# A change to a kernel

A Trainium2 kernel in raw Bass. Each change is traced through the code before it is run; then its result is given, and at the end why.

## The inputs

From the reference program:

~~~python
D_MODEL = 1024
BATCH = 1
SEQ = 512
DEPTH = 1
MIX_WIDTH = D_MODEL
CONV_WIDTH = MIX_WIDTH // 2
CONV_GROUPS = 8
CONV_K = 3
RET_WIDTH = MIX_WIDTH - CONV_WIDTH
RET_HEADS = 4
RET_HEAD_DIM = RET_WIDTH // RET_HEADS
RET_CHUNK = 128
ROPE_BASE = 10000.0
D_FF = 4 * D_MODEL
NORM_EPS = 1e-6
IN_COLS = 3 * CONV_WIDTH + 4 * RET_WIDTH
HEAD_DIM = 64
N_FOX_HEADS = 8
N_DSA_HEADS = 8
N_IDX_HEADS = 4
IDX_DIM = 64
TOPK_MAX = 256
Q_BLOCK = 128
N_BUCKETS = 32
MAX_DISTANCE = 128
D_FF_2 = 4 * D_MODEL
EPS = 1e-6
FOX_W = N_FOX_HEADS * HEAD_DIM
DSA_W = N_DSA_HEADS * HEAD_DIM
SPLIT_SIZES = [
    FOX_W, FOX_W, FOX_W,
    N_FOX_HEADS,
    DSA_W, DSA_W, DSA_W,
    N_IDX_HEADS * IDX_DIM,
    IDX_DIM,
    N_IDX_HEADS,
    D_MODEL, D_MODEL,
]
D_IN = int(sum(SPLIT_SIZES))
SPLIT_POINTS = [int(v) for v in np.cumsum(SPLIT_SIZES)[:-1]]
_drawn_inputs = setup_inputs
def setup_inputs(seed=0):
    out = dict(first_inputs(seed))
    for name, value in second_inputs(seed + 1).items():
        if name != "x":
            out[name + "_2"] = value
    return out
def setup_inputs(seed=0):
    import zlib
    import numpy as np
    out = dict(_drawn_inputs(seed))
    spreads = {}
    factors = {'ret_norm_g': 2.887,
     'g_norm1_2': 5.156,
     'b_forget_2': 7.234,
     'g_norm2_2': 3.928,
     'g_final_2': 2.906}
    for name, (base, spread) in spreads.items():
        noise = np.random.default_rng([zlib.crc32(name.encode()), seed]).standard_normal(out[name].shape)
        drawn = base * np.exp(spread * noise) if base else spread * noise
        out[name] = __import__('jax').numpy.asarray(drawn.astype(out[name].dtype))
    for name, factor in factors.items():
        out[name] = (out[name] * factor).astype(out[name].dtype)
    return out
~~~

## The kernel

This version passes the check below. Parts that the changes do not touch are left out, as marked.

~~~python
from contextlib import ExitStack
import concourse.bass as bass
import numpy as np
from concourse import mybir
F32 = mybir.dt.float32
F32R = mybir.dt.float32r
BF16 = mybir.dt.bfloat16
ALU = mybir.AluOpType
ACT = mybir.ActivationFunctionType
P = 128
T = 512
NT = T // P
D = 1024
KC = D // P
QW = D // 2
NQ = QW // P
DFF = 4 * D
NF = DFF // D
HEADS = 8
HD = 64
# ... lines 21 to 24 left out
AHEAD = 2
BUCKETS = 32
NREL = T + P
MASKED = -3.0e38
TAKEN = -3.4e38
SA, SB, TR, OU = 4, 5, 6, 7
TURNS = (TR, 3)
LOOK = 4
KEYROW = (NT - 1) * P
# ... lines 34 to 41 left out
VAT = {}
# ... lines 43 to 56 left out
TAT = {}
# ... lines 58 to 63 left out
def tables():
# ... lines 65 to 73 left out
    half = P // 2
# ... lines 75 to 83 left out
def selection_plan(counts):
    rounds = [(i, n) for i in range(1, NT) for n in range(TOPK // 8)]
    assert sum(counts) == len(rounds)
    return [[rounds.pop(0) for _ in range(c)] for c in counts]
def before(name):
    return KC * NORMS.index(name)
# ... lines 90 to 97 left out
    def __init__(self, before, n, k, dmas=()):
# ... lines 99 to 108 left out
def build(nc, tab, x, norm1_g, w_in, conv_w, conv_norm_g, ret_norm_g, w_out, norm2_g, w_up, w_down,
# ... lines 110 to 119 left out
    st_mlp = Stage(st_out, NF * 4, 4)
# ... lines 121 to 129 left out
    st_mlp2 = Stage(st_out2, NF * 4, 4)
    bias_rows = nc.dram_tensor("bias_rows", [HEADS, P, NREL], F32).ap()
    forget_rows = nc.dram_tensor("forget_rows", [HEADS, T], F32).ap()
    gate_vec = nc.dram_tensor("gate_vec", [D], F32).ap()
    ctx = ExitStack()
    with ctx:
        def sb(name, shape, dt=F32, where=ctx):
            return where.enter_context(nc.sbuf_tensor(name, shape, dt))
        sems = {}
        def sem(name):
            if name not in sems:
                sems[name] = ctx.enter_context(nc.semaphore(name))
            return sems[name]
        xres = sb("xres", [P, KC, T])
        u_hi, u_lo = sb("u_hi", [P, KC, T], F32R), sb("u_lo", [P, KC, T], F32R)
# ... lines 145 to 154 left out
        ident = small[:, TAT["ident"]:TAT["ident"] + P]
        group64 = small[:, TAT["group64"]:TAT["group64"] + P]
        identb, causalb = sb("identb", [P, P], BF16), sb("causalb", [P, P], BF16)
        ones = sb("ones", [P, P])
# ... lines 159 to 165 left out
        rowsum, rinv, mneg = sb("rowsum", [P, 8]), sb("rinv", [P, 8]), sb("mneg", [P, 8])
# ... lines 167 to 173 left out
        nsq = sb("nsq", [P, 2, T])
        nrs = sb("nrs", [P, T])
# ... lines 176 to 201 left out
        adaw = sb("adaw", [P, 2, 6 * D // 4], where=one)
# ... lines 203 to 229 left out
        last = ExitStack()
# ... lines 231 to 233 left out
        ps = ctx.enter_context(nc.psum_tensor("ps", [P, 8, T], F32))
# ... lines 235 to 245 left out
        def _(sp):
            def load(st, s, i, *pairs):
                sp.wait_ge(raw_ready[s], st.raws[s])
                wait(sp, lo_ready[s], st.turn(s, i))
                dst = raw[:, s, :].rearrange("p (k m) -> p k m", k=KC)
# ... lines 251 to 285 left out
            for name, n in VECS[1:]:
                src = rows[name]
                if name == "conv_w":
                    src = src.rearrange("t (j p) -> (t j) p", p=P)
                elif name == "c_2":
                    src = src.rearrange("a (j p) -> (a j) p", p=P)
                else:
                    src = src.rearrange("(j p) -> j p", p=P)
# ... lines 294 to 311 left out
            def ada_load(q, d, i, b):
                sp.wait_ge(sem(f"ada_used{b}"), q * 4 + 2 * d + i + 1)
                src = w_ada_2.rearrange("(q k p) n -> q k p n", q=NF, p=P)[
# ... lines 315 to 324 left out
            def quarter(q, last=False):
# ... lines 326 to 332 left out
                for i in range(2):
                    for s in range(4):
                        src = w_down.rearrange("(q k p) n -> q p k n", q=NF, p=P)[
# ... lines 336 to 359 left out
            def tab_load(p):
                if p >= 2:
                    sp.wait_ge(sem("att_logit"), 8 * (p - 1))
                dst = tab2[:, 2 * (p % 2):2 * (p % 2) + 2, :]
                if p < NQ:
                    src = bass.AP(forget_rows.tensor, 2 * p * T, [[0, P], [T, 2], [1, T]])
                else:
                    src = bass.AP(bias_rows.tensor, P - 1 + 2 * (p - NQ) * P * NREL,
                                  [[NREL - 1, P], [P * NREL, 2], [1, T]])
                sp.dma_start(dst, src).then_inc(sem("tab_in"), 16)
# ... lines 370 to 395 left out
            for dst, src in ((gate_row, gate_vec), (gfin_row, g_final_2)):
                sp.dma_start(dst[:], bass.AP(src.tensor, src.offset, [[0, P], [1, D]])).then_inc(sem("rows_in"), 16)
            with sp.Fori(0, NF) as q:
# ... lines 399 to 401 left out
                with sp.Fori(0, 2) as r:
                    for s in range(4):
                        src = w_mlp2_2.rearrange("(q k p) n -> q p k n", q=NF, p=P)[
# ... lines 405 to 415 left out
        def _(pool):
            for s in range(1, SLOTS):
                pool.sem_inc(lo_ready[s], 1)
            pool.memset(ones[:], 1.0).then_inc(sem("const"), 1)
            pool.memset(epsc[:], EPS).then_inc(sem("const"), 1)
# ... lines 421 to 424 left out
            for half in range(2):
                c = slice(half * NQ * P, (half + 1) * NQ * P)
                pool.wait_ge(hi_ready[0], half + 1)
# ... lines 428 to 430 left out
            for st in (st_ret, st_conv, st_out, st_mlp, st_idx, st_val, st_att, st_bra, st_out2, st_mlp2):
# ... lines 432 to 434 left out
                elif st.n == 1:
                    for s in range(st.k):
                        if st is st_idx and s == 2:
                            pool.wait_ge(sem("norm_u"), before("n3") + KC)
# ... lines 439 to 444 left out
        def _(pe):
            def unit(st, s, i, r_hi, r_lo, chunk_ready=None, part=(0, KC), cols=P, ks=range(KC), bank=None,
                     opens=True, closes=True):
# ... lines 448 to 470 left out
            def both_sums():
                pe.wait_ge(sem("total_f"), KC)
                pe.wait_ge(sem("total"), sums_before("n3") + KC)
                for i in range(NT):
                    t = slice(i * P, (i + 1) * P)
                    pe.matmul(ps[:, TR, 2 * i:2 * i + 1], nt[:, 1, t], ones[:, 0:1], start=(i == 0), stop=False)
                    pe.matmul(ps[:, TR, 2 * i + 1:2 * i + 2], nt[:, 2, t], ones[:, 0:1], start=False, stop=False)
                pe.wait_ge(sem("norm_sq"), sums_before("n3") + KC)
                pe.wait_ge(sem("squares"), 4)
                for i in range(NT):
                    last = pe.matmul(ps[:, TR, 2 * i:2 * i + 2], nsq[:, (KC - 1) % 2, i * P:(i + 1) * P], gones[:],
                                     start=False, stop=(i == NT - 1))
                last.then_inc(sem("norm_sum"), 1)
            def roots_turned(half):
                bank, src, done = ((SA, nrs, "norm_rinv"), (3, nsq[:, 0, :], "rinv_f"))[half]
                for i in range(NT):
                    t = slice(i * P, (i + 1) * P)
                    pe.wait_ge(sem("roots_spread"), NT * (1 + half) + i + 1)
                    last = pe.transpose(ps[:, bank, t], src[:, t], ident)
                last.then_inc(sem(done), 1)
            def two_units(st, i, r_hi, r_lo, chunk_ready, ks=range(KC), part=(0, KC), lag=0):
                for step in range(part[0], part[1] + lag):
                    for s in range(2):
                        n = step - lag * s
                        if part[0] <= n < part[1]:
                            unit(st, s, i, r_hi, r_lo, chunk_ready if s == 0 else None, part=(n, n + 1), ks=ks,
                                 opens=(n == 0), closes=(n == KC - 1))
            for s in range(SLOTS):
                pe.sem_inc(used[s], 1)
# ... lines 500 to 506 stand in the diff
            def turn_chunks(c):
                pe.wait_ge(sem(f"x_in{c}"), 16)
                for m in (2 * c, 2 * c + 1):
                    if m == NT - 1:
# ... lines 511 to 516 stand in the diff
            def bias_rows_made():
                pe.wait_ge(sem("bias_in"), 32)
                pe.matmul(ps[0:HEADS, SB, :], rbias[:], oneh[:, 0:T], start=True, stop=True)
                pe.matmul(ps[0:HEADS, OU, 0:P], rbias[:], oneh[:, T:NREL], start=True, stop=True
                          ).then_inc(sem("brow_done"), 1)
                pe.wait_ge(sem("vrow_in"), 16 * (len(VECS) - 1))
                pe.transpose(ps[:, OU, P:P + NVEC], vrow[:], ident[0:NVEC, 0:NVEC]).then_inc(sem("brow_done"), 1)
            def ret_scores(p):
                pe.wait_ge(sem("qk_ready"), 2 * p + 2)
                for b in range(NT):
                    pe.matmul(ps[:, SA + b, 0:T - b * P], kf[:, b * P:(b + 1) * P], qf[:, b * P:T],
# ... lines 528 to 561 left out
            def rv_first():
                pe.wait_ge(hi_ready[0], 1)
                pe.wait_ge(sem("norm_hi"), before("n1") + 1)
# ... lines 565 to 568 left out
                pe.wait_ge(sem("norm_u"), before("n1") + 1)
# ... lines 570 to 576 left out
            for k in range(1, KC - 2):
                pe.wait_ge(lo_ready[k // 2], st_rv.turn(k // 2, 0) + 1)
                pe.wait_ge(sem("norm_u"), before("n1") + k + 1)
# ... lines 580 to 586 left out
            pe.wait_ge(sem("norm_u"), before("n1") + KC)
# ... lines 588 to 591 left out
            pe.wait_ge(sem("x_ready"), KC)
            pe.wait_ge(sem("roots_spread"), NT)
# ... lines 594 to 635 left out
            def mlp_up(st, norm, q, i, between=None):
                two_units(st, q * 4 + i, u_hi, u_lo, lambda k: pe.wait_ge(sem("norm_u"), before(norm) + k + 1))
# ... lines 638 to 651 left out
            mlp_up(st_mlp, "n2", 0, 0, lambda: square_sum("n2"))
            mlp_up(st_mlp, "n2", 0, 1)
            with pe.Fori(0, 2) as i:
                mlp_down(st_mlp, "mlp", 0, i)
            mlp_parts(st_mlp, "mlp", "n2", 1, NF - 1)
            with pe.Fori(0, 2) as i:
                mlp_up(st_mlp, "n2", NF - 1, i)
            mlp_down(st_mlp, "mlp", NF - 1, 0)
            def ada_rows(n, at, opens=True, closes=True):
                for g in range(4):
                    j = 4 * n + g
                    last = pe.matmul(ps[32 * g:32 * g + 32, SB, :], pick[:, 32 - at:64 - at], acc[:, j * QW:(j + 1) * QW],
                                     start=opens, stop=closes)
                if closes:
                    last.then_inc(sem("ada_sum"), 1)
# ... lines 667 to 673 stand in the diff
            ada_rows(0, 0)
            for s in range(4):
# ... lines 676 to 686 stand in the diff
                for k in range(KC):
                    c = slice(k * P, (k + 1) * P)
                    pe.wait_ge(sem("norm_hi"), before("n3") + k + 1)
                    for s in range(2):
# ... lines 691 to 698 left out
                        pe.wait_ge(sem("ada_ready"), 1)
                    pe.matmul(ps[:, OU, :], w_hi[:, 2, c], u_hi[:, k, :], start=(k == 0), stop=False)
                    pe.wait_ge(sem("norm_u"), before("n3") + k + 1)
                    for s in range(2):
# ... lines 703 to 709 stand in the diff
                for k in range(KC):
                    last = pe.matmul(ps[:, OU, :], w_lo[:, 2, k * P:(k + 1) * P], u_hi[:, k, :], start=False, stop=(k == KC - 1))
                last.then_inc(used[2], 1)
            def two_units_early(st, i, name):
                for k in range(KC):
                    c = slice(k * P, (k + 1) * P)
                    pe.wait_ge(sem("norm_hi"), before(name) + k + 1)
# ... lines 717 to 722 left out
                    pe.wait_ge(sem("norm_u"), before(name) + k + 1)
                    for s in range(2):
                        last = pe.matmul(ps[:, s, :], w_hi[:, s, c], u_lo[:, k, :], start=False, stop=(k == KC - 1))
# ... lines 726 to 745 left out
            def s_step(p, n):
# ... lines 747 to 752 left out
                bank, at = SA + hh, 2 * (p % 2) + hh
# ... lines 754 to 769 left out
            def pv(p, i):
# ... lines 771 to 774 left out
                for j in range(i + 1):
                    for hh in range(2):
                        b = HD * hh
                        at = j * KEYROW + i * P
# ... lines 779 to 874 left out
            def turn_row(bank, i, c):
                for m in range(4):
                    last = pe.transpose(ps[:, bank, m * P:(m + 1) * P], xres[:, 4 * c + m, i * P:(i + 1) * P], ident)
                last.then_inc(sem("x_turned"), 1)
# ... lines 879 to 888 left out
            def down_rows(q, r):
                n = q * 4 + 2 + r
                for s in range(SLOTS):
                    pe.wait_ge(lo_ready[s], st_mlp2.turn(s, n) + 1)
# ... lines 893 to 902 left out
                    if s < SLOTS - 1:
                        for kk in range(2):
                            hidden(kk)
                            for i in range(NT):
                                if s == 0 and kk == 0:
                                    pe.wait_ge(bank_free[i], st_mlp2.turn(i, n))
# ... lines 909 to 915 left out
            def last_down_rows():
# ... lines 917 to 923 left out
                for k in range(KC // 2):
                    pe.wait_ge(lo_ready[k // 2], st_mlp2.turn(k // 2, n) + 1)
                    for i in range(NT):
                        if k == 0:
                            pe.wait_ge(bank_free[i], st_mlp2.turn(i, n))
# ... lines 929 to 931 left out
                for i in range(NT - 1):
                    for k in range(KC // 2, KC):
                        if i == 0:
                            pe.wait_ge(lo_ready[k // 2], st_mlp2.turn(k // 2, n) + 1)
# ... lines 936 to 963 left out
        def _(act):
            def cast(st, s, i):
# ... lines 966 to 970 left out
                act.activation(w_hi[:, s, :], raw[:, s, :], ACT.Copy).then_inc(hi_ready[s], 1)
            def ahead(st, s, i):
                t = s + AHEAD
                if t >= st.k:
                    t, i = t - st.k, i + 1
                cast(st, t, i)
            def fetch_sqrt():
                act.activation(spare[:], epsc[:], ACT.Sqrt)
            def square(name, m, x_sem, x0, n=None):
                n = m if n is None else n
                act.wait_ge(sem(x_sem), x0 + m + 1)
                wait(act, sem("total"), sums_before(name) + m)
                act.activation(nsq[:, n % 2:n % 2 + 1, :], xres[:, ds(m, 1), :], ACT.Square
                               ).then_inc(sem("norm_sq"), 1)
            def row_copy(n, bank, i, c):
                act.wait_ge(sem("x_turned"), KC + n + 1)
                act.activation(xrow[:, i, c * QW:(c + 1) * QW], ps[:, bank, :], ACT.Copy).then_inc(sem("xrow_ready"), 1)
            def ada_row_copy(half):
                act.wait_ge(sem("ada_sum"), 2 * half + 1)
                act.activation(adaw[:, half, 0:QW], ps[:, SB, :], ACT.Copy).then_inc(sem("arow_ready"), 1)
            def norm(name, shift):
                if name == "n3":
                    act.wait_ge(sem("both_sums"), 2)
# ... lines 994 to 999 stand in the diff
                                   ).then_inc(sem("norm_root"), 1)
                    for m in range(KC):
                        if m in (0, 1):
                            row_copy(m, (SB, TR)[m], m, 0)
                        act.wait_ge(sem("norm_t"), KC * SHIFTED.index(name) + m + 1)
                        act.activation(u_hi[:, m, :], xg[:, m, :], ACT.Copy).then_inc(sem("norm_hi"), 1)
                        if 2 <= m <= 4:
                            row_copy(m, (OU, 2, 3)[m - 2], (2, 0, 1)[m - 2], (0, 1, 1)[m - 2])
                    return
                for m in range(KC):
# ... lines 1010 to 1017 stand in the diff
            act.dma_start(vrow[0:KC, :], norm1_g.rearrange("(j p) -> j p", p=P)).then_inc(sem("gain_in"), 16)
            act.dma_start(small[:, P:SMALL], tab[:, P:SMALL]).then_inc(sem("small_in"), 16)
            act.wait_ge(sem("const"), 2)
            fetch_sqrt()
            def first_half(half):
                c = slice(half * QW, (half + 1) * QW)
                act.wait_ge(*((sem("w_first"), 16) if half == 0 else (raw_ready[0], 16)))
                act.activation(w_hi[:, 0, c], raw[:, 0, c], ACT.Copy).then_inc(hi_ready[0], 1)
            def value_evac(st, r, i0=0, i1=NT):
                for i in range(i0, i1):
                    if i < NT - 1:
                        act.wait_ge(sem("values"), (NT - 1) * r + i + 1)
                    else:
                        act.wait_ge(used[SLOTS - 1], st.turn(SLOTS - 1, 0 if st is st_rv else r - 1) + 1)
                    if st is st_rv:
                        act.activation(vtok[:, i, :], ps[:, i, :], ACT.Copy, scale=rootc[:, i:i + 1]).then_inc(bank_free[i], 1)
                    else:
                        act.activation(vtoks[:, r - 1, i, :], ps[:, i, :], ACT.Copy).then_inc(bank_free[i], 1)
# ... lines 1036 to 1043 stand in the diff
                if m % 2 and m // 2 + 1 < SLOTS:
                    cast(st_rv, m // 2 + 1, 0)
            cast(st_ret, 0, 0)
            for c in range(NT):
# ... lines 1048 to 1051 left out
            act.wait_ge(sem("const"), 2)
            act.wait_ge(sem("x_squared"), NT)
            act.activation(rootc[:], rootc[:], ACT.Sqrt, bias=epsc[:, 0:1], scale=1.0 / D
# ... lines 1055 to 1061 left out
            act.activation(r1[:], ps[:, SA, :], ACT.Copy).then_inc(sem("r1_ready"), 1)
            act.wait_ge(sem("brow_done"), 1)
            act.activation(fbrow[:, 0:T], ps[0:HEADS, SB, :], ACT.Copy, scale=HD ** 0.5).then_inc(sem("brow_read"), 1)
            act.wait_ge(sem("brow_done"), 2)
            act.activation(fbrow[:, T:NREL], ps[0:HEADS, OU, 0:P], ACT.Copy, scale=HD ** 0.5).then_inc(sem("brow_read"), 1)
            act.activation(vec[:, KC:NVEC], ps[:, OU, P + KC:P + NVEC], ACT.Copy).then_inc(sem("vec_ready"), 1)
# ... lines 1068 to 1077 left out
            def ret_hi(p):
                act.wait_ge(sem("ret_y"), p + 1)
                act.activation(y_hi[:, ds(NQ + p, 1), :], nt[:, 1:2, :], ACT.Copy).then_inc(sem("ret_hi"), 1)
# ... lines 1081 to 1097 left out
            def csq(j):
                act.wait_ge(sem("ycv_done"), j + 1)
                wait(act, sem("conv_sum"), j)
                act.activation(nsq[:, 1, :], ycv[:], ACT.Square).then_inc(sem("csq_ready"), 1)
# ... lines 1102 to 1105 left out
            def conv_hi(p):
                act.wait_ge(sem("conv_t"), p + 1)
                act.activation(y_hi[:, ds(p, 1), :], nt[:, 0:1, :], ACT.Copy).then_inc(sem("conv_hi"), 1)
# ... lines 1109 to 1126 left out
            for i in range(KC // 4):
                for s in range(4):
# ... lines 1129 to 1133 left out
                    act.activation(u_hi[:, ds(i * 4 + s, 1), :], xres[:, ds(i * 4 + s, 1), :], ACT.Copy,
                                   scale=vec[:, ds(VAT["norm2_g"] + i * 4 + s, 1)]).then_inc(sem("norm_hi"), 1)
                    square("n2", i * 4 + s, "x_mixed", 0, s)
            def mlp(st, name, next_norm):
                def up(q, i, behind=None):
                    for s in range(4):
                        ahead(st, s, q * 4 + i)
# ... lines 1141 to 1145 left out
                        act.activation(nsq[:, s % 2, :], ps[:, s, :], ACT.Relu).then_inc(bank_free[s], 1)
                        act.wait_ge(bank_free[s], st.turn(s, q * 4 + i) + 1)
                        act.activation(y_hi[:, ds(i * 4 + s, 1), :], nsq[:, s % 2:s % 2 + 1, :], ACT.Square
                                       ).then_inc(sem("mlp_hi"), 1)
                        if behind:
                            behind(s)
# ... lines 1152 to 1158 stand in the diff
                            if m == 4:
# ... lines 1160 to 1165 stand in the diff
                        for n, bank, i, c in ((5, SB, 3, 0), (6, TR, 2, 1), (7, OU, 3, 1)):
                            row_copy(n, bank, i, c)
                def row_square(i):
                    if i == 0:
# ... lines 1170 to 1173 left out
                if st is st_mlp2:
# ... lines 1175 to 1200 left out
            act.activation(rfin[:], ps[:, 3, :], ACT.Copy).then_inc(sem("root_f"), 1)
            for s in range(2):
                ahead(st_idx, s + 1, 0)
            for s in range(2):
                act.wait_ge(used[s], st_idx.turn(s, 0) + 1)
                act.activation(qi[:, s, P:T], ps[:, s, P:T], ACT.Copy).then_inc(bank_free[s], 1)
            act.wait_ge(used[2], st_idx.turn(2, 0) + 1)
            act.activation(fw[0:HD, :], ps[HD:P, OU, :], ACT.Copy).then_inc(sem("fw_ready"), 1)
            act.activation(ki[0:HD, :], ps[0:HD, OU, :], ACT.Copy).then_inc(sem("ki_ready"), 1)
            act.activation(ki[HD:P, :], ps[0:HD, OU, :], ACT.Copy).then_inc(sem("ki_ready"), 1)
# ... lines 1211 to 1217 left out
            act.activation(nt[0:HEADS, 1, :], nt[0:HEADS, 1, :], ACT.Exp, scale=-1.0).then_inc(sem("fgate_act"), 1)
# ... lines 1219 to 1221 left out
            def relu(n):
# ... lines 1223 to 1226 left out
                act.activation(nsq[:, n % 2, 0:(i + 1) * P], ps[:, SA + n % 2, 0:(i + 1) * P], ACT.Relu,
                               scale=HD ** -0.5).then_inc(sem("relu_ready"), 1)
            def q_hi(g, dup):
                at = 2 * (g % 2)
                if not dup:
                    act.wait_ge(used[0], st_att.turn(0, g) + 1)
                    act.activation(q_up[0:HD, at, :], ps[0:HD, 0, :], ACT.Copy).then_inc(sem("q_hi"), 1)
                    act.activation(q_up[HD:P, at + 1, :], ps[HD:P, 0, :], ACT.Copy).then_inc(sem("q_hi"), 1)
                else:
                    act.activation(q_up[HD:P, at, :], ps[0:HD, 0, :], ACT.Copy).then_inc(sem("q_hi"), 1)
                    act.activation(q_up[0:HD, at + 1, :], ps[HD:P, 0, :], ACT.Copy).then_inc(sem("q_hi"), 1)
            def k_hi(g):
                at = 2 * (g % 2)
                act.wait_ge(used[1], st_att.turn(1, g) + 1)
                act.activation(k_both[0:HD, at, :], ps[0:HD, 1, :], ACT.Copy).then_inc(sem("k_hi"), 1)
                act.activation(k_both[HD:P, at + 1, :], ps[HD:P, 1, :], ACT.Copy).then_inc(sem("k_hi"), 1)
# ... lines 1243 to 1257 left out
            def y_evac(p):
                act.wait_ge(sem("att_o"), NT * (p + 1))
                act.activation(y_hi[:, ds(p, 1), :], ps[:, OU:OU + 1, :], ACT.Copy).then_inc(sem("att_hi"), 1)
# ... lines 1261 to 1293 left out
            def gate_copy(s):
                act.wait_ge(used[s], st_bra.turn(s, 0) + 1)
                act.activation(gates[:, s, :], ps[:, s, :], ACT.Copy).then_inc(bank_free[s], 1)
# ... lines 1297 to 1382 left out
            def quarter_square(h, dst):
                act.wait_ge(sem("mlp_x"), x_done + 2 * NT + 1 + h)
                c = slice(QW + h * QW // 2, QW + (h + 1) * QW // 2)
                act.activation(sqout[:, c], xrow[:, NT - 1, c], ACT.Square, accum_out=dst).then_inc(sem("row_squares"), 1)
# ... lines 1387 to 1413 left out
        def _(dve):
# ... lines 1415 to 1418 left out
            def add_square(name, m, n=None):
# ... lines 1420 to 1422 left out
                sq = nsq[:, n % 2, :]
# ... lines 1424 to 1430 left out
            def norm(name, gain, shift):
                if name == "n3":
                    dve.wait_ge(sem("norm_sum"), NORMS.index(name))
                    f, g = ps[:, TR, 0:2 * NT:2], ps[:, TR, 1:2 * NT:2]
                    dve.tensor_scalar(mneg[:, 0:NT], f, EPS / D, EPS * EPS, ALU.mult, ALU.add
                                      ).then_inc(sem("both_sums"), 1)
                    dve.wait_ge(sem("both_sums"), 1)
                    dve.scalar_tensor_tensor(mneg[:, 0:NT], g, 1.0 / D, mneg[:, 0:NT], ALU.mult, ALU.add
# ... lines 1439 to 1451 stand in the diff
                    dve.wait_ge(sem("norm_hi"), before(name) + m + 1)
                    if name == "n3":
                        dve.scalar_tensor_tensor(u_lo[:, m, :], nt[:, m % 3, :], ada[:, shift + m:shift + m + 1],
                                                 u_hi[:, m, :], ALU.add, ALU.subtract).then_inc(sem("norm_u"), 1)
                    else:
                        dve.tensor_tensor(u_lo[:, m, :], xg[:, m, :], u_hi[:, m, :], ALU.subtract
                                          ).then_inc(sem("norm_u"), 1)
                for m in range(KC):
                    if m >= 3:
                        dve.wait_ge(sem("norm_u"), before(name) + m - 2)
                    if name == "n3":
                        dve.scalar_tensor_tensor(nt[:, m % 3, :], xres[:, m, :], gain(m), ps[:, SA, :], ALU.mult, ALU.mult
                                                 ).then_inc(sem("norm_t"), 1)
                    else:
# ... lines 1466 to 1468 left out
                        dve.scalar_tensor_tensor(xg[:, m, :], nrs[:], ada[:, shift + m:shift + m + 1], xg[:, m, :],
# ... lines 1470 to 1473 left out
            def col(name):
                return lambda m: vec[:, VAT[name] + m:VAT[name] + m + 1]
# ... lines 1476 to 1479 left out
            dve.sem_inc(sem("acc_done"), 1)
            dve.wait_ge(sem("gain_in"), 32)
            dve.tensor_copy(identb[:], ident).then_inc(sem("masks"), 1)
            dve.memset(prod[:, 0:2], 0.0).then_inc(sem("masks"), 1)
# ... lines 1484 to 1499 stand in the diff
            dve.reciprocal(rootc[:], rootc[:]).then_inc(sem("norm_rinv"), 1)
            dve.wait_ge(sem("norm_rinv"), 1)
            dve.wait_ge(sem("const"), 2)
            for i in range(NT):
                dve.tensor_scalar(osb[:, i * P:(i + 1) * P], ones[:], rootc[:, i:i + 1], None, ALU.mult
                                  ).then_inc(sem("roots_spread"), 1)
# ... lines 1506 to 1511 left out
            def rotate(s, j, dst):
# ... lines 1513 to 1517 left out
                dve.tensor_tensor(dst[:], ps[:, s, :], cosr, ALU.mult).then_inc(bank_free[s], 1)
                dve.wait_ge(sem("swapped"), 4 * j + 2 * s + 2)
                dve.wait_ge(bank_free[s], st_ret.turn(s, j) + 1)
                dve.tensor_tensor(dst[:], dst[:], nt[:, 2, :], ALU.add).then_inc(sem("rotated"), 1)
# ... lines 1522 to 1529 left out
            def ret_scale(p):
                dve.wait_ge(sem("ret_root"), p + 1)
                dve.reciprocal(mneg[:, 0:NT], rinv[:, 0:NT]).then_inc(sem("ret_rinv"), 1)
                dve.wait_ge(sem("ret_rinv"), p + 1)
                for i in range(NT):
                    t = slice(i * P, (i + 1) * P)
                    dve.tensor_scalar(osb[:, t], ps[:, OU, t], mneg[:, i:i + 1], None, ALU.mult).then_inc(sem("ret_scaled"), 1)
# ... lines 1537 to 1625 left out
            def ada_piece(q, d, i, b):
# ... lines 1627 to 1631 left out
                if isinstance(q, int) and q == 0 and d == 0:
                    dve.tensor_scalar(a, adaw[:, b, :], c, None, ALU.mult).then_inc(sem("acc_done"), 1)
                else:
                    dve.scalar_tensor_tensor(a, adaw[:, b, :], c, a, ALU.mult, ALU.add).then_inc(sem("acc_done"), 1)
                dve.wait_ge(sem("acc_done"), 2 * n + b + 2)
                dve.sem_inc(sem(f"ada_used{b}"), 1)
            def wout(st, scale, done, next_norm, gained=False):
                clear_total(next_norm)
                for i in range(KC // 4):
                    for s in range(4):
                        m = i * 4 + s
                        add(st, i, s, m, m, scale(m), done)
                        if gained:
                            gained_lo("n2", m, "norm2_g")
                        else:
                            dve.tensor_scalar(xg[:, m, :], xres[:, m, :], gain2[:, m:m + 1], None, ALU.mult
# ... lines 1648 to 1651 left out
                            ada_piece(0, 0, 0, s // 2)
            dve.wait_ge(sem("brow_out"), 16)
            wout(st_out, lambda m: 1.0, "x_mixed", "n2", gained=True)
            def modulation(half):
# ... lines 1656 to 1662 stand in the diff
                                      vec[:, VAT["b_ada_2"]:VAT["b_ada_2"] + 6 * KC][:, c].rearrange("p (g b) -> p g b", g=4),
                                      ALU.add).then_inc(sem("ada_ready"), 1)
                dve.wait_ge(sem("ada_ready"), 1 + 2 * half)
                at = KC + half * 3 * KC
                dve.scalar_tensor_tensor(gain[:], ada[:, at:at + KC], 1.0, vec[:, g_at:g_at + KC],
                                         ALU.add, ALU.mult).then_inc(sem("gains"), 1)
                if half == 0:
# ... lines 1670 to 1672 left out
            def mlp(st, name, next_norm, factor):
                def up_step(q, i, s):
# ... lines 1675 to 1677 left out
                    dve.tensor_tensor(nt[:, s % 2, :], nsq[:, s % 2, :], nsq[:, s % 2, :], ALU.mult
# ... lines 1679 to 1691 left out
                def down(q, i, last=False):
                    for s in range(4):
# ... lines 1694 to 1698 left out
                        dve.tensor_tensor(nt[:, 0, :], ps[:, s, :], factor[:], ALU.mult
                                          ).then_inc(bank_free[s], 1)
                        dve.wait_ge(bank_free[s], st.turn(s, q * 4 + 2 + i) + 1)
                        dve.tensor_tensor(xres[:, ds(m, 1), :], nt[:, 0:1, :], xres[:, ds(m, 1), :], ALU.add
# ... lines 1703 to 1709 stand in the diff
                dve.tensor_scalar(factor[:], ps[:, SA, :], 1.0 / D, EPS, ALU.mult, ALU.add
                                  ).then_inc(sem("mean_sq"), 1)
                dve.wait_ge(sem("mean_sq"), MLPS.index(name) + 1)
                dve.reciprocal(factor[:], factor[:]).then_inc(sem("factor"), 1)
# ... lines 1714 to 1724 left out
            def mlp_rows():
                st, name = st_mlp2, "mlp2"
                facts = rinv[:, 0:NT]
# ... lines 1728 to 1803 left out
                def last_quarter(h):
# ... lines 1805 to 1810 left out
                    at = h * QW // 2
# ... lines 1812 to 1833 left out
            dve.tensor_copy(gones[:, 0:1], ones[:, 0:1]).then_inc(sem("squares"), 1)
            dve.tensor_copy(gones[:, 1:2], gsq[:, KC - 1:KC]).then_inc(sem("squares"), 1)
            for at, n, value in ((0, 32, 0.0), (32, 1, 1.0), (33, 31, 0.0)):
                dve.memset(pick[:, at:at + n], value).then_inc(sem("squares"), 1)
# ... lines 1838 to 1850 left out
            dve.wait_ge(sem("norm_u"), before("n3") + KC)
# ... lines 1852 to 1857 left out
            dve.memset(nrs[0:HEADS, :], 1.0).then_inc(sem("fgate_abs"), 1)
            dve.wait_ge(sem("wi_turned"), 1)
            for i in range(NT):
                last = dve.tensor_scalar(wtok[:, IDX_HEADS * i:IDX_HEADS * (i + 1)],
                                         ps[:, TR, i * 64 + 32:i * 64 + 32 + IDX_HEADS], IDX_HEADS ** -0.5, None, ALU.mult)
            last.then_inc(sem("wtok_ready"), 1)
            def forget_gates():
# ... lines 1865 to 1868 left out
                dve.wait_ge(sem("fgate_abs"), 2)
                dve.tensor_tensor_scan(nt[0:HEADS, 0, :], nrs[0:HEADS, :], nt[0:HEADS, 2, :], 0.0, ALU.mult, ALU.add
                                       ).then_inc(sem("fgate_log"), 1)
                dve.wait_ge(sem("fgate_log"), 2)
# ... lines 1873 to 1879 stand in the diff
                        dve.wait_ge(sem("iscore"), i)
                    wk = work[:, i - 1, 0:(i + 1) * P]
                    r = (TOPK // 8) * (i - 1) + n
                    dve.max(top8[:], wk).then_inc(sem("selection"), 1)
# ... lines 1884 to 1889 left out
            for n in range(IDX_HEADS * (NT - 1)):
# ... lines 1891 to 1897 left out
                if h == 0:
                    dve.tensor_scalar(wk, nsq[:, n % 2, 0:keys], w, 0.0, ALU.mult, ALU.add).then_inc(sem("idx_acc"), 1)
# ... lines 1900 to 1920 left out
            def weights(p, i):
                dve.wait_ge(sem("att_exp"), 8 * p + 2 * i + 2)
                dve.reciprocal(rinv[:, 2 * i:2 * i + 2], rowsum[:, 2 * i:2 * i + 2]).then_inc(sem("att_rinv"), 1)
                dve.wait_ge(sem("att_rinv"), NT * p + i + 1)
                for n in (2 * i, 2 * i + 1):
                    dve.tensor_scalar(prob(n), prob(n), rinv[:, n:n + 1], None, ALU.mult).then_inc(sem("att_prob"), 1)
# ... lines 1927 to 1936 left out
            def q_lows(g):
                at = 2 * (g % 2)
# ... lines 1939 to 1945 left out
            def k_lows(g):
                at = 2 * (g % 2)
# ... lines 1948 to 2039 left out
~~~

## The check

Each version is built for the chip and then run in the instruction-level simulator with its race detector on. The run must end, and the outputs must be finite and agree with the reference within bounds. A version can fail by a data race, a semaphore race, a deadlock, NaN or inf, wrong values, a read of memory that it has not written, or a refusal by the build. The simulator fills memory that was never written with NaN and refuses most reads of bytes that still belong to an earlier tile.

## Change 1, to the kernel above

~~~diff
--- before.py
+++ after.py
@@ -500,7 +500,7 @@
             def turn_in(i, m):
                 return pe.transpose(ps[:, SA + m % 4, i * P:(i + 1) * P], xtok[:, i, m * P:(m + 1) * P], ident)
             pe.wait_ge(sem("const"), 1)
-            for _ in range(14):
+            for _ in range(9):
                 pe.matmul(ps[:, NT - 1, 0:P], ones[:], ones[:], start=True, stop=True)
             pe.wait_ge(sem("gain_in"), 32)
             pe.transpose(ps[:, KC - 1, 0:KC], vrow[0:KC, :], ident[0:KC, 0:KC]).then_inc(sem("gain_turned"), 1)
@@ -511,6 +511,7 @@
                         pe.wait_ge(sem("gain_ready"), 1)
                     if m >= NT:
                         pe.wait_ge(sem("x_ready"), m - NT + 1)
+                        pe.wait_ge(sem("norm_u"), before("n1") + m - NT + 1)
                     for i in range(NT):
                         last = turn_in(i, m)
                     last.then_inc(sem("x_turned"), 1)
@@ -667,7 +668,7 @@
             def ada_turned(half):
                 pe.wait_ge(sem("arow_ready"), half + 1)
                 for b in range(4):
-                    last = pe.transpose(ps[:, (OU, TR)[half], b * P:(b + 1) * P], adaw[:, half, b * P:(b + 1) * P], ident)
+                    last = pe.transpose(ps[:, (OU, SB)[half], b * P:(b + 1) * P], adaw[:, half, b * P:(b + 1) * P], ident)
                 last.then_inc(sem("ada_sum"), 1)
             pe.wait_ge(sem("acc_done"), PIECES - 1)
             pe.wait_ge(sem("squares"), 7)
@@ -676,11 +677,12 @@
                 unit(st_mlp, s, NF * 4 - 1, y_hi, y_lo)
                 if s == 1:
                     ada_turned(0)
-            both_sums()
             pe.wait_ge(sem("acc_done"), PIECES + 1)
             ada_rows(1, 0, closes=False)
+            ada_rows(2, 1, opens=False)
+            both_sums()
+            ada_turned(1)
             roots_turned(0)
-            ada_rows(2, 1, opens=False)
             roots_turned(1)
             def idx_units():
                 st, q = st_idx, slice(P, T)
@@ -703,7 +705,6 @@
                         last = pe.matmul(ps[:, s, q], w_hi[:, s, c], u_lo[:, k, q], start=False, stop=(k == KC - 1))
                         if k == KC - 1:
                             last.then_inc(used[s], 1)
-                ada_turned(1)
                 for k in range(KC):
                     pe.matmul(ps[:, OU, :], w_hi[:, 2, k * P:(k + 1) * P], u_lo[:, k, :], start=False, stop=False)
                 pe.wait_ge(lo_ready[2], st.turn(2, 0) + 1)
@@ -994,6 +995,11 @@
                     act.activation(rinv[:, 0:NT], mneg[:, 0:NT], ACT.Sqrt).then_inc(sem("norm_root"), 1)
                     act.wait_ge(sem("both_sums"), 3)
                     act.activation(rinv[:, NT:2 * NT], mneg[:, NT:2 * NT], ACT.Sqrt).then_inc(sem("norm_root"), 1)
+                    act.wait_ge(sem("both_sums"), 5)
+                    act.wait_ge(sem("const"), 2)
+                    for i in range(NT):
+                        act.activation(nsq[:, 0, i * P:(i + 1) * P], ones[:], ACT.Copy, scale=rinv[:, NT + i:NT + i + 1]
+                                       ).then_inc(sem("roots_spread"), 1)
                 else:
                     act.wait_ge(sem("norm_sum"), NORMS.index(name))
                     act.activation(nrs[:], ps[:, SA, :], ACT.Sqrt, bias=epsc[:, 0:1], scale=1.0 / D
@@ -1010,8 +1016,6 @@
                     act.wait_ge(sem("norm_t"), KC * SHIFTED.index(name) + m + 1)
                     act.activation(u_hi[:, m, :], nt[:, m % 3, :], ACT.Identity,
                                    bias=ada[:, shift + m:shift + m + 1]).then_inc(sem("norm_hi"), 1)
-                    if m == 2:
-                        ada_row_copy(1)
             for s in range(1, SLOTS):
                 act.sem_inc(hi_ready[s], 1)
             act.dma_start(small[:, 0:P], tab[:, 0:P]).then_inc(sem("gain_in"), 16)
@@ -1036,8 +1040,8 @@
             first_half(0)
             act.wait_ge(sem("gain_ready"), 1)
             for m in range(KC):
-                act.wait_ge(sem("x_ready"), m + 1)
-                act.activation(u_hi[:, m, :], xres[:, m, :], ACT.Copy,
+                act.wait_ge(sem("x_turned"), m + 1)
+                act.activation(u_hi[:, m, :], ps[:, SA + m % 4, :], ACT.Copy,
                                scale=vec[:, VAT["norm1_g"] + m:VAT["norm1_g"] + m + 1]).then_inc(sem("norm_hi"), 1)
                 if m == 0:
                     first_half(1)
@@ -1152,7 +1156,12 @@
                     act.wait_ge(sem("mlp_sq"), q * KC + i * 4 + (mlp_before(name) + 4))
                 def down(q, i, last=False):
                     for s in range(4):
-                        if not (last and st is st_mlp2 and s + AHEAD >= 4):
+                        if last and st is st_mlp:
+                            if s < 3:
+                                ahead(st, s, q * 4 + 2 + i)
+                            if s == 2:
+                                ahead(st, 3, q * 4 + 2 + i)
+                        elif not (last and s + AHEAD >= 4):
                             ahead(st, s, q * 4 + 2 + i)
                         if last is not False and st is st_mlp:
                             m = i * 4 + s
@@ -1160,6 +1169,7 @@
                                 ada_row_copy(0)
                             if m == KC - 1:
                                 ahead(st_idx, 0, 0)
+                                ada_row_copy(1)
                             square(next_norm, m, "mlp_x", mlp_before(name) + (NF - 1) * KC)
                 def last_copies(s):
                     if s == 1:
@@ -1439,13 +1449,15 @@
                                              ).then_inc(sem("both_sums"), 1)
                     dve.tensor_scalar(mneg[:, NT:2 * NT], f, 1.0 / D, EPS, ALU.mult, ALU.add
                                       ).then_inc(sem("both_sums"), 1)
-                    for half, dst in ((0, nrs), (1, nsq[:, 0, :])):
+                    for half in range(2):
                         c = slice(half * NT, (half + 1) * NT)
                         dve.wait_ge(sem("norm_root"), ROOTED.index(name) + 1 + half)
                         dve.reciprocal(rinv[:, c], rinv[:, c]).then_inc(sem("both_sums"), 1)
-                        dve.wait_ge(sem("both_sums"), 4 + half)
+                        if half:
+                            break
+                        dve.wait_ge(sem("both_sums"), 4)
                         for i in range(NT):
-                            dve.tensor_scalar(dst[:, i * P:(i + 1) * P], ones[:], rinv[:, half * NT + i:half * NT + i + 1], None,
+                            dve.tensor_scalar(nrs[:, i * P:(i + 1) * P], ones[:], rinv[:, i:i + 1], None,
                                               ALU.mult).then_inc(sem("roots_spread"), 1)
                     dve.wait_ge(sem("norm_rinv"), INVERTED.index(name) + 1)
                 def lo(m):
@@ -1484,16 +1496,14 @@
             dve.wait_ge(sem("gain_turned"), 1)
             dve.tensor_copy(vec[:, 0:KC], ps[:, KC - 1, 0:KC]).then_inc(sem("gain_ready"), 1)
             dve.wait_ge(sem("gain_ready"), 1)
-            def gained_lo(name, m, at):
+            def gained_lo(name, m, at, src=None):
                 dve.wait_ge(sem("norm_hi"), before(name) + m + 1)
-                dve.scalar_tensor_tensor(u_lo[:, m, :], xres[:, m, :], col(at)(m), u_hi[:, m, :],
+                dve.scalar_tensor_tensor(u_lo[:, m, :], xres[:, m, :] if src is None else src, col(at)(m), u_hi[:, m, :],
                                          ALU.mult, ALU.subtract).then_inc(sem("norm_u"), 1)
-            for c in range(NT):
-                for m in (2 * c, 2 * c + 1):
-                    dve.wait_ge(sem("x_turned"), m + 1)
-                    dve.tensor_copy(xres[:, m, :], ps[:, SA + m % 4, :]).then_inc(sem("x_ready"), 1)
-                for m in (2 * c, 2 * c + 1):
-                    gained_lo("n1", m, "norm1_g")
+            for m in range(KC):
+                dve.wait_ge(sem("x_turned"), m + 1)
+                dve.tensor_copy(xres[:, m, :], ps[:, SA + m % 4, :]).then_inc(sem("x_ready"), 1)
+                gained_lo("n1", m, "norm1_g", ps[:, SA + m % 4, :])
             dve.wait_ge(sem("small_in"), 16)
             dve.tensor_copy(causalb[:], small[:, TAT["causal"]:TAT["causal"] + P]).then_inc(sem("masks"), 1)
             dve.wait_ge(sem("norm_root"), 1)
@@ -1656,7 +1666,7 @@
                 a = 16 * half
                 gain, g_at = (gain1, VAT["g_norm1_2"]) if half == 0 else (gain2, VAT["g_norm2_2"])
                 dve.wait_ge(sem("ada_sum"), 2 * half + 2)
-                turned_ada = ps[:, (OU, TR)[half], :].rearrange("p (b g r) -> p g b r", b=4, g=4)
+                turned_ada = ps[:, (OU, SB)[half], :].rearrange("p (b g r) -> p g b r", b=4, g=4)
                 for n in range(1 + half):
                     c = slice(a + 16 * n, a + 16 * (n + 1))
                     dve.tensor_tensor(ada[:, c].rearrange("p (g b) -> p g b", g=4), turned_ada[:, :, :, n],
@@ -1703,7 +1713,7 @@
                                           ).then_inc(sem("mlp_x"), 1)
                         if last and m < KC - 1:
                             add_square(next_norm, m)
-                        if last and m == KC - 3:
+                        if last and m == KC - 1:
                             modulation(0)
                 up(0)
                 dve.wait_ge(sem("norm_sum"), NORMS.index("n2"))
@@ -1873,7 +1883,7 @@
                 dve.tensor_scalar(nt[0:HEADS, 1, :], nt[0:HEADS, 0, :], -(HD ** 0.5), None, ALU.mult
                                   ).then_inc(sem("forget_ready"), 1)
             dve.wait_ge(sem("wtok_ready"), 1)
-            plan = selection_plan((2, 2, 2, 2, 20, 2, 1, 1, 0, 0, 0) + (1,) * 4 * NQ)
+            plan = selection_plan((2, 2, 2, 2, 16, 2, 2, 1, 1, 1, 1) + (1,) * 4 * NQ)
             def rounds(part):
                 for i, n in plan[part]:
                     if n == 0:
~~~

### Trace

1. The diff, hunk by hunk.
   - Warm-up matmuls into bank 3 go from 14 to 9.
   - `turn_chunks` gains a wait on `norm_u`.
   - `ada_turned(1)` writes SB (bank 5), not TR (6).
   - The PE tail becomes `ada_rows(1)`, `ada_rows(2)`, `both_sums`, `ada_turned(1)`, `roots_turned(0)`, `roots_turned(1)`. `ada_turned(1)` leaves `idx_units`.
   - ACT's n3 norm spreads the second root into `nsq[:, 0]`. `ada_row_copy(1)` leaves the norm loop.
   - ACT's first norm reads PSUM bank `SA + m % 4`, not `xres`.
   - ACT's last st_mlp `down` reorders its casts and gains `ada_row_copy(1)` at m = 7.
   - DVE's n3 norm keeps only the first spread.
   - DVE's first norm takes `u_lo` from PSUM, chunk by chunk.
   - `modulation(1)` reads SB, and `modulation(0)` moves from m = 5 to m = 7.
   - The selection plan has new counts.

2. Warm-up. Each of the matmuls has `start=True, stop=True`, and nothing printed reads the result. The count carries no semaphore, so nine serve as well as fourteen.

3. First norm, PE side. Bank `SA + m % 4` is reused at m = 4..7. Could PE overwrite it while ACT or DVE still reads? For m = 4 PE waits `x_ready` 1 and `norm_u` base + 1. `norm_u` 1 comes from `gained_lo(0)`, which first waits `norm_hi` 1, and that is ACT's read of bank 4. For m = 7 it waits `norm_u` 4, which covers chunk 3's three reads. `x_ready` covers the copy. The new wait closes the reuse.

4. Is there a cycle? Inside `turn_chunks`, `x_turned` 1..4 wait only for `x_in` and `gain_ready`. `gain_ready` comes from `gain_turned`, which PE issues earlier. ACT at m = 0 needs `gain_ready` and `x_turned` 1. DVE at m = 0 needs `x_turned` 1, then `norm_hi` 1. PE at m = 4 needs `norm_u` 1, available by then. ACT's `cast(st_rv, 1, 0)` after m = 1 was already there, and DVE's lows already waited on `norm_hi`. For m = 7, `norm_u` 4 needs ACT's m = 3, which needs `x_turned` 4. No cycle in the printed waits.

5. Operands. `gained_lo` now reads one PSUM tensor, with `u_hi` and the `vec` column in SBUF. The Trainium skill allows a VectorE instruction one PSUM tensor input, so this is legal. Later bank SA writers: PE waits `norm_u` base + KC before the roots section, so all eight reads are done.

6. ACT and DVE reading one bank. After `x_turned` m + 1, `dve.tensor_copy(xres[:, m, :], ps[:, SA + m % 4, :])` and `act.activation(u_hi[:, m, :], ps[:, SA + m % 4, :], ...)` have no order between them. The Trainium skill's PSUM page says that on silicon two engines in one bank and quadrant collide, reads against reads included. That is a real hazard on the chip. In the simulator two reads leave the same bytes; whether its detector counts a pair of reads is not settled by any printed line. The second DVE read, `gained_lo`, is ordered behind ACT by `norm_hi`. So one pair remains open as a risk of kind B, eight times over.

7. `xres` readers. ACT no longer waits `x_ready` here. `u_hi` does not read `xres` any more, so no uncovered read arises in the printed loop. ACT's lines 1048 to 1051 are left out.

8. `ada_sum` counts. `ada_rows(0)` gives 1, `ada_turned(0)` 2, `ada_rows(2)` 3, `ada_turned(1)` 4. `ada_row_copy(1)` waits 2·1 + 1 = 3, `modulation(1)` waits 4. Does `ada_rows(1)` overwrite SB before `ada_row_copy(0)` has read it? `ada_turned(0)` waited `arow_ready` 1, earlier on PE. Does `ada_turned(1)` overwrite SB before its second copy? It waits `arow_ready` 2, given by that copy. Both are held.

9. The moved `ada_row_copy(1)` blocks ACT before square 7. PE needs units 0..3 and `acc_done` PIECES + 1 to reach `ada_sum` 3; it needs no square 7, because `both_sums` now stands after both `ada_rows`. Then ACT squares chunk 7, `norm_sq` reaches KC, and `both_sums` proceeds. The copy writes `adaw[:, 1, 0:512]`; all pieces have been read by `acc_done` PIECES + 1. The call sites of the last pieces on DVE are left out; the printed waits show no cycle.

10. ACT's casts in the last `down`. Trips: s = 0 casts slot 2, s = 1 slot 3, s = 2 slot 0 then slot 1 of the next turn, s = 3 none, then `ahead(st_idx, 0, 0)` casts slot 2. Formerly s = 3 cast slot 1. The set is the same, with slot 1 one step earlier. It needs PE's unit 1, which precedes `ada_turned(0)`. That in turn needs `ada_row_copy(0)` under `m == 4`, already issued. For st_mlp2 the `elif` equals the old condition.

11. `modulation(0)` at m = 7 waits `ada_sum` 2, which PE posts after unit 1. The idx OU matmul still waits `ada_ready` 1, so OU is not overwritten early. DVE's n3 norm comes after it.

12. SB after `modulation(1)`. The next printed user is the idx score, `relu` reading `SA + n % 2`. What PE waits on before its first score, and where `modulation(1)` is called, is left out. No verdict rests on it.

13. The root spread. DVE's `both_sums` values: 1, 2, 3, then 4 after the first reciprocal, 5 after the second, then `break`. ACT waits 5, so `rinv[:, 4:8]` is final, and waits `const` 2 for `ones`. `roots_spread`: DVE gives 5..8, ACT 9..12, and PE waits NT·(1 + half) + i + 1, that is 5..8 and 9..12. Could ACT's increments pass DVE's? The reciprocal giving 5 is issued after the four spreads, and the Trainium skill calls VectorE's queue strict FIFO.

14. `nsq[:, 0]` beforehand: square 6 was read by DVE's `add_square(6)`, which `total`, then `norm_sum` and `both_sums` order before ACT's write. `both_sums` itself reads `nsq[:, 1]`. PE reads slot 0 only after `roots_spread`.

15. Selection plan. Old first eleven: 2+2+2+2+20+2+1+1 = 32. New: 2+2+2+2+16+2+2+1+1+1+1 = 32. With 16 ones both sum to 48 over 27 parts. Block i = 1 still ends in part 4 (8 + 8 rounds), and block 3 still starts at part 11. Block 2 now ends in part 10 instead of 7; its consumers are left out.

16. Weighing. Every changed count and every reuse of a bank closes on printed waits. The riskiest access is ACT's read of `ps[:, SA + m % 4, :]` beside DVE's copy. Its overwrite is closed by `pe.wait_ge(sem("norm_u"), before("n1") + m - NT + 1)`. The unordered pair of reads changes no value, but a bank-conflict report would fail it as B. A pass is the likelier forecast, with that as the main doubt.

Verdict before the run: it passes the check (chance of passing: 62 in 100).

### Result

The version failed with a data race.

~~~text
PsumBankConflict: PSUM bank conflict (core 0): Activation READ(ps) and the earlier DVE READ(ps) both use PSUM bank 4, partitions 0-31, and nothing orders them: the earlier instruction is DVE instruction #4 and engine Activation is only synchronized with DVE instructions through #3.
Prior Instruction I-8655 : DVE TensorCopy wait:S[x_turned]>=1 out=[dt.float32@xres_set:[[4096, 128], [1, 512]]] in=[dt.float32@ps_set+2048:[[4096, 128], [1, 512]]]  update:S[x_ready]++1
Current Instruction I-6845 : ACT Activation wait:S[x_turned]>=1 out=[dt.float32r@u_hi_set:[[4096, 128], [1, 512]]] in=[dt.float32@ps_set+2048:[[4096, 128], [1, 512]], 0, dt.float32@vec_set:[[124, 128], [1, 1]], 0] func=ActivationFunctionType.Copy  update:S[norm_hi]++1
~~~

## Trying a fix

Step 6 found this fault: the message's `PSUM bank 4` is `SA` at m = 0, I-8655 is the DVE copy and I-6845 the ACT read. The copy needs a wait on `norm_hi`; placing it on DVE keeps ACT free of the copy.

~~~diff
--- before.py
+++ after.py
@@ -1503,4 +1503,5 @@
             for m in range(KC):
                 dve.wait_ge(sem("x_turned"), m + 1)
+                dve.wait_ge(sem("norm_hi"), before("n1") + m + 1)
                 dve.tensor_copy(xres[:, m, :], ps[:, SA + m % 4, :]).then_inc(sem("x_ready"), 1)
                 gained_lo("n1", m, "norm1_g", ps[:, SA + m % 4, :])
~~~

ACT's read of each bank now precedes both DVE reads, for all eight chunks. PE's reuse at m = 4..7 still waits for `x_ready` and `norm_u`. `x_ready` comes later, but printed ACT waits in this loop no longer need it, so no cycle shows. The main remaining doubt is a fault hidden so far: bank SB after `ada_turned(1)`, or the block 2 selection, whose consumers are left out. Chance of passing: 75 in 100.

The patched version passed the check.

The added `norm_hi` wait puts ACT's read before the copy as well, where `gained_lo` was already behind it, and the run no longer reports the conflict; the patched version was not run on a chip. This cures the fault. It gives up the overlap of the copy with ACT's read, and leaves the waits on `x_turned` in front of the copy and on `norm_hi` inside `gained_lo` redundant there. The forecast's doubts about SB and block 2 were guesses at left-out lines.

## Why change 1 failed

Two engines that access one PSUM bank and quadrant need an order between them, two reads included. The rule stands in the message and on the PSUM page that step 6 names. Before the change, ACT read `xres` after `x_ready`, so DVE alone read the bank.

A chip is at risk from the failing version as well: that page reports ScalarE-read with VectorE-read raising `PSUM_COLLISION` on 20/20 executes when the streams overlapped, mostly with wrong data. This kernel was not run on one.

The trace in hindsight. Step 6 found the exact pair, then left it open by supposing that a pair of reads might not count, since "two reads leave the same bytes".

The check's list of failures does not name a PSUM bank conflict, so no printed line settled what the detector counts. But the PSUM page, cited in that very step, includes reads against reads, and that was reason enough to forecast a failure.

Step 16 says the pair "changes no value". For the chip this contradicts the same page, which reports colliding readers mostly getting wrong data. Step 16 is right that the PE wait on `norm_u` closes the overwrite, but that wait orders only a later overwrite of the bank, not the two readers against each other. Its claim that "Every changed count and every reuse of a bank closes on printed waits" goes too far: step 12 had left the reuse of SB after `modulation(1)`, and step 15 the consumers of block 2, to lines that are not printed.

Step 3 holds, and the patched version still relies on its wait for the reuse of bank 7.

To carry over. When a change moves a ScalarE read from an SBUF copy to the PSUM bank that VectorE is copying out, look for an order between the two readers themselves: a shared wait on the producer does not order them, and accesses by two engines to one bank and quadrant that nothing orders count as a conflict, two reads included.
